# A change to a kernel

A Trainium2 kernel in raw Bass. Each change is traced through the code before it is run; then its result is given, and at the end why.

## The inputs

From the reference program:

~~~python
D_MODEL = 2048
BATCH = 1
SEQ = 256
DEPTH = 2
SSM_GROUP = 16
SSM_STATE = 64
SSM_GROUPS = D_MODEL // SSM_GROUP
HEAD_DIM = 128
N_HEADS = D_MODEL // HEAD_DIM
D_FF = 11 * D_MODEL // 4
CONV_WIDTH = 3
BLOCK_Q = 128
N_A_LAYERS = max(1, DEPTH // 2)
N_B_LAYERS = DEPTH - N_A_LAYERS
N_MOD = 6
NORM_EPS = 1e-6
STEP_MIN = 1e-3
STEP_MAX = 1e-1
FORGET_BIAS_MEAN = 3.0
kernel_name = "yoco_s5_fox_convffn_adaln"
~~~

The reference program's inputs, by name, type and shape:

~~~text
x: float32 [1, 256, 2048]
c: float32 [1, 2048]
mod_w: float32 [2, 2048, 12288]
mod_b: float32 [2, 12288]
norm_mix_g: float32 [2, 2048]
norm_ffn_g: float32 [2, 2048]
ssm_w_in: float32 [1, 2048, 2048]
ssm_log_step: float32 [1, 128]
ssm_a_re: float32 [1, 128, 64]
ssm_a_im: float32 [1, 128, 64]
ssm_b_re: float32 [1, 128, 64, 16]
ssm_b_im: float32 [1, 128, 64, 16]
ssm_c_re: float32 [1, 128, 16, 64]
ssm_c_im: float32 [1, 128, 16, 64]
ssm_d: float32 [1, 128, 16]
ssm_glu_w: float32 [1, 2048, 2048]
ssm_glu_b: float32 [1, 2048]
ssm_w_out: float32 [1, 2048, 2048]
kv_mod_w: float32 [2048, 4096]
kv_mod_b: float32 [4096]
kv_norm_g: float32 [2048]
kv_w: float32 [2048, 4112]
forget_b: float32 [16]
attn_w_q: float32 [1, 2048, 2048]
attn_w_out: float32 [1, 2048, 2048]
ffn_w_up: float32 [2, 2048, 11264]
ffn_conv_w: float32 [2, 3, 11264]
ffn_conv_b: float32 [2, 11264]
ffn_w_down: float32 [2, 5632, 2048]
final_norm_g: float32 [2048]
~~~

## The kernel

This version passes the check below. Parts that the changes do not touch are left out, as marked.

~~~python
from contextlib import ExitStack
import concourse.bass as bass
from concourse import mybir
F32 = mybir.dt.float32
F32R = mybir.dt.float32r
ALU = mybir.AluOpType
ACT = mybir.ActivationFunctionType
AX_X = mybir.AxisListType.X
P = 128
D = 2048
S = 256
KT = D // P
TB = S // P
FF = 11 * D // 4
FT = FF // P
HEADS = 16
GROUPS, STATE, GW = 128, 64, 16
# ... lines 18 to 21 left out
ROUND = 12582912.0
TWO_PI_1 = 6.28125
# ... lines 24 to 30 stand in the diff
GU = KT // UK
DU = FT // UK
SH_M0, SC_M0, G_M0, SH_F0, SC_F0, G_F0, SH_KV, SC_KV, SH_M1, SC_M1, G_M1, SH_F1, SC_F1, G_F1 = range(14)
U_IN = 0
U_GLU = U_IN + 2 * GU
U_OUT = U_GLU + 2 * GU
U_UP0 = U_OUT + 2 * GU
U_DOWN0 = U_UP0 + 11 * GU
U_K = U_DOWN0 + 2 * DU
U_V = U_K + 2 * GU
U_Q = U_V + 2 * GU
U_AO = U_Q + 2 * GU
U_UP1 = U_AO + 2 * GU
U_DOWN1 = U_UP1 + 11 * GU
U_END = U_DOWN1 + 2 * DU
XG = KT
XD0 = XG + 2 * GU + KT
XD1 = XD0 + 2 * DU + 3 * KT
# ... lines 49 to 59 stand in the diff
            emit(i * step, j)
def trunk(nc, x, c, mod_w, mod_b, norm_mix_g, norm_ffn_g, ssm_w_in, ssm_log_step, ssm_a_re, ssm_a_im,
# ... lines 62 to 65 left out
    with ctx:
        top = [16512]
        def sb(name, shape, dt=F32, at=None):
            n = 2 if dt == mybir.dt.bfloat16 else 4
            for d in shape[1:]:
                n *= d
            if at is None:
                at = top[0]
                top[0] += (n + 31) // 32 * 32
# ... lines 75 to 83 stand in the diff
        h = sb("h", [P, 2, KT, S], F32R)
        big_at = top[0]
        big = sb("big", [P, 3, KT, S])
        acc_at = top[0]
        mod_acc = sb("mod_acc", [P, D])
        ones = sb("ones", [P, P])
# ... lines 90 to 96 left out
        cT = sb("cT", [P, KT])
        half_pi = sb("half_pi", [P, 1])
        eps = sb("eps", [P, 1])
        scr_at = top[0]
# ... lines 101 to 103 left out
        def gain(n, kt=None):
            return gains[:, n * KT:(n + 1) * KT] if kt is None else gains[:, n * KT + kt:n * KT + kt + 1]
        u_t = big[:, 0]
# ... lines 107 to 109 left out
        ffg = sb("ffg", [P, 48, S], at=big_at)
# ... lines 111 to 122 left out
        prod = sb("prod", [P, 4, 2, S], at=scr_at)
        yb = sb("yb", [P, 2, S], at=scr_at + 8192)
# ... lines 125 to 130 stand in the diff
        fc = sb("fc", [P, 4, S], at=scr_at + 1536)
        fw_raw = sb("fw_raw", [P, KT, HEADS], at=scr_at + 5632)
# ... lines 133 to 135 left out
        att = sb("att", [P, 4, 384], at=scr_at + 5632)
        att_t = sb("att_t", [P, 2, 384], at=scr_at + 5632 + 6144)
# ... lines 138 to 144 stand in the diff
        x_loaded, nat_loaded, ab_loaded, bc_loaded, fw_loaded = (
            sem("x_loaded"), sem("nat_loaded"), sem("ab_loaded"), sem("bc_loaded"), sem("fw_loaded"))
        consts, silu_done, rest_loaded, b_loaded, c_loaded = (
            sem("consts"), sem("silu_done"), sem("rest_loaded"), sem("b_loaded"), sem("c_loaded"))
        prep_red, gs_done, fc_zero, iota_done, zhi_done, zlo_done, x_out, copied, f_act = (
            sem("prep_red"), sem("gs_done"), sem("fc_zero"), sem("iota_done"), sem("zhi_done"), sem("zlo_done"), sem("x_out"), sem("copied"), sem("f_act"))
        turned, turned_out = sem("turned"), sem("turned_out")
        prep_act, prep_dve, bar_done = sem("prep_act"), sem("prep_dve"), sem("bar_done")
# ... lines 153 to 159 stand in the diff
        s_sg, s_zg = sem("s_sg"), sem("s_zg")
        conv_act, conv_1, conv_2, silu_c, ffg_done = (
            sem("conv_act"), sem("conv_1"), sem("conv_2"), sem("silu_c"), sem("ffg_done"))
        fw_split, f_sum, f_evac, f_turn, f_step, f_cum, sel_done, mask_done = (
            sem(n) for n in ("fw_split", "f_sum", "f_evac", "f_turn", "f_step", "f_cum", "sel_done", "mask_done"))
        a_s, a_masked, a_max, a_neg, a_exp, a_rec, a_p, a_t, a_tc, a_o, a_ohi, a_olo = (
            sem(f"a_{n}") for n in ("s", "masked", "max", "neg", "exp", "rec", "p", "t", "tc", "o", "ohi", "olo"))
        o_scaled, o_turned, o_copied, stored = sem("o_scaled"), sem("o_turned"), sem("o_copied"), sem("stored")
        block = ctx.enter_context(nc.Block())
        def rows(w):
            return w.rearrange("(t p) n -> p t n", p=P)
        w_in_v, glu_v, w_out_v = rows(ssm_w_in[0]), rows(ssm_glu_w[0]), rows(ssm_w_out[0])
# ... lines 172 to 174 left out
        mod_v = [rows(mod_w[0]), rows(kv_mod_w), rows(mod_w[1])]
        def mod_section(s):
            return (0, s) if s < SH_KV else (1, s - SH_KV) if s < SH_M1 else (2, s - SH_M1)
# ... lines 178 to 191 stand in the diff
            def load_pair(wv, col, base, s=None):
                for g in range(2):
                    def one(k, j):
                        load_w(lambda r: wv[:, bass.ds(k * UK + (j * UK + r), 1), col + UC * g:col + UC * (g + 1)], base + GU * g + j, k)
                        if s is not None:
                            load_m(s, GU * g + j, k)
# ... lines 198 to 204 left out
            def load_down(layer, base, sections=None):
                for g in range(2):
                    def one(k, j, m):
                        load_w(lambda r: down_v[layer][:, bass.ds(k * UK + (j * UK + r), 1), UC * g:UC * (g + 1)], base + DU * g + j, k)
                        if m:
                            load_m(sections[g], j, k)
# ... lines 211 to 233 stand in the diff
                load_up(0, i + 1, U_UP0 + 16, i * 16, s=(SH_KV, i))
            with sp.Fori(0, 2) as i:
# ... lines 236 to 251 left out
        N_BATCH = 30
        @block.gpsimd
        def _(pool):
# ... lines 255 to 287 left out
            pool.wait_ge(turned_out, N_BATCH)
            s5(0)
            with pool.Fori(1, 8) as m:
# ... lines 291 to 296 stand in the diff
            pool.wait_ge(ffg_done, 11)
            pool.memset(fc[:, :, :], 0.0).then_inc(fc_zero, 1)
# ... lines 299 to 312 left out
        def _(act):
# ... lines 314 to 366 left out
                    turn_out(B_CT + 4 * n + b, c_t[:, n, 4 * b:4 * b + 4].rearrange("p t s -> p (t s)"), scale=(1.0, -1.0)[n])
            for n in range(2):
# ... lines 369 to 382 stand in the diff
                act.wait_ge(mod_ready, shift + 1)
                def one(k, j):
                    act.wait_ge(scaled, k + (KT * n + j + 1))
# ... lines 386 to 399 stand in the diff
                def f(g):
                    act.wait_ge(w_used, base + GU * (g + 1))
                    src = psum[:, 4 * g:4 * g + 4]
                    if len(dst(g).shape) == 4:
# ... lines 404 to 413 stand in the diff
                ge(act, s_prod, m * 8 + 2 * (q - 1))
                act.wait_ge(s_r, m * 4 + (q + 1))
# ... lines 416 to 420 left out
            def s5(m):
# ... lines 422 to 424 left out
                act.activation(u_t[:, bass.ds(m * 2, 2)], yb[:, :], ACT.Gelu_apprx_tanh).then_inc(s_g, 1)
            s5(0)
# ... lines 427 to 439 stand in the diff
                        t = 4 * b + j
                        act.activation(big[:, 1, 8 * g + t], psum[:, 4 * g + t // 2, S * (t % 2):S * (t % 2 + 1)], ACT.Sigmoid,
                                       bias=gain(GLUB, 8 * g + t)).then_inc(s_sg, 1)
                for b in range(2):
# ... lines 444 to 453 stand in the diff
                    act.wait_ge(w_used, g * GU + (up_base + GU))
                    for t in range(8):
                        tile = g * 4 + (t if t < 4 else t - 4 + FT)
                        a = act.activation(conv[:, t], psum[:, bank + t // 2, S * (t % 2):S * (t % 2 + 1)], ACT.Identity,
# ... lines 458 to 492 stand in the diff
            plain_pair(U_K, copy_out(U_K, 2, lambda g: big[:, 0, 8 * g:8 * g + 8].rearrange("p (b t) s -> p b (t s)", b=4)))
            plain_pair(U_V, copy_out(U_V, 4, lambda g: v_nat[:, :, UC * g:UC * g + UC].rearrange("p t (b n) -> p t b n", b=2)))
# ... lines 495 to 502 left out
            def heads(i):
# ... lines 504 to 509 left out
                for e in range(4):
                    act.wait_ge(a_t, i * 4 + (e + 1))
                    ge(act, a_o, i * 4 + (e - 1))
                    act.activation(att_t[:, e % 2], psum[:, 4 + e % 2, 0:384], ACT.Copy).then_inc(a_tc, 1)
# ... lines 514 to 516 left out
            def out_hi(i, e):
                act.wait_ge(a_o, i * 4 + (e + 1))
                act.activation(h[:, 0, bass.ds(i * 4 + e, 1)], psum[:, 6 + e % 2, 0:S].unsqueeze(1), ACT.Copy).then_inc(a_ohi, 1)
# ... lines 520 to 529 stand in the diff
        @block.vector
# ... lines 531 to 548 stand in the diff
                dve.tensor_tensor(modT[:, bass.ds(sdyn + s, 1)], psum[:, bank, 0:KT].unsqueeze(1),
# ... lines 550 to 567 stand in the diff
            mod_add(SH_M0, 1)
            RE, IM, DRE, DIM, MAG, TURN, SIN, COS, K1, K2, FR, FI = range(12)
            seen = [0]
            def pd(ins):
                ins.then_inc(prep_dve, 1)
# ... lines 573 to 623 left out
            for n, (a, b, op) in enumerate(((0, 1, ALU.subtract), (1, 0, ALU.add))):
                if n:
                    dve.wait_ge(bar_done, 4)
                dve.tensor_tensor(b_tmp[:, 0], b_raw[:, a], f_r, ALU.mult).then_inc(bar_done, 1)
                dve.tensor_tensor(b_tmp[:, 1], b_raw[:, b], f_i, ALU.mult).then_inc(bar_done, 1)
# ... lines 629 to 631 left out
                    dve.tensor_tensor(b_bar[r, n, :, g, :], b_tmp[r, 0], b_tmp[r, 1], op).then_inc(bar_done, 1)
                mod_add(SH_M0, 6 + n)
# ... lines 634 to 643 stand in the diff
                if sums is not None:
                    i, bank = sums
# ... lines 646 to 658 left out
                def scale_x(k, j):
                    dve.scalar_tensor_tensor(out=buf[:, bass.ds(k + j, 1)], in0=xT[:, bass.ds(k + j, 1)], scalar=gain_of(k + j),
                                             in1=rstd[:, :].unsqueeze(1), op0=ALU.mult, op1=ALU.mult).then_inc(scaled, 1)
                def rest(k, j):
                    dve.wait_ge(xhi_done, k + (XN[n] + j + 1))
                    dve.scalar_tensor_tensor(out=h[:, 1, bass.ds(k + j, 1)], in0=buf[:, bass.ds(k + j, 1)],
                                             scalar=modT[:, shift, bass.ds(k + j, 1)], in1=h[:, 0, bass.ds(k + j, 1)].bitcast(F32),
                                             op0=ALU.add, op1=ALU.subtract).then_inc(xlo_done, 1)
# ... lines 667 to 686 stand in the diff
                    dve.wait_ge(w_used, base + units * (g + 1))
                    dve.wait_ge(mod_ready, section + 1)
                    for t in range(8):
# ... lines 690 to 700 stand in the diff
                dve.wait_ge(s_v, m * 4 + (q + 1))
# ... lines 702 to 750 left out
            with dve.Fori(1, 8) as m:
                s5(m)
# ... lines 753 to 759 stand in the diff
                    dve.wait_ge(s_sg, t + 4)
                    dve.tensor_tensor(big[:, 1, t:t + 4], big[:, 1, t:t + 4], big[:, 0, t:t + 4], ALU.mult).then_inc(s_zg, 1)
                for b in range(2):
# ... lines 763 to 784 stand in the diff
                norm(n, sq, scale, shift, NF0 + layer, sums)
                def taps(g, bank):
                    for b in range(4):
                        dve.wait_ge(conv_act, g * 4 + (4 * gbase + b + 1))
                        for lag, tap, done in ((1, 1, conv_1), (2, 0, conv_2)):
                            if lag == 2:
                                dve.wait_ge(conv_1, g * 4 + (4 * gbase + b + 1))
                            for t in (2 * b, 2 * b + 1):
                                tile = g * 4 + (t if t < 4 else t - 4 + FT)
                                c0 = S * (t % 2)
                                ins = dve.scalar_tensor_tensor(
                                    out=conv[:, t, lag:], in0=psum[:, bank + b, c0:c0 + S - lag],
                                    scalar=convT[:, layer, tap, bass.ds(tile, 1)], in1=conv[:, t, lag:], op0=ALU.mult, op1=ALU.add)
# ... lines 798 to 836 stand in the diff
            pair(U_K, none, SC_F1)
            pair(U_V, none, G_F1)
            dve.wait_ge(f_sum, 1)
            dve.tensor_copy(f_nat[:, :, :], psum[:, 0, 0:TB * HEADS].rearrange("p (t n) -> p t n", t=TB)).then_inc(f_evac, 1)
            dve.wait_ge(f_turn, 1)
            dve.wait_ge(fc_zero, 1)
            dve.tensor_scalar(fc[0:HEADS, 0], psum[0:HEADS, 1, 0:S], fb[:, :], None, ALU.add).then_inc(f_step, 1)
# ... lines 844 to 855 left out
            def heads(i):
# ... lines 857 to 864 left out
                for e in range(4):
# ... lines 866 to 868 left out
                    for tb, (c0, c1) in enumerate(((0, P), (P, 3 * P))):
                        ins = dve.tensor_scalar(att[:, e, c0:c1], att[:, e, c0:c1], stat[:, 2, e, tb:tb + 1], None, ALU.mult)
                    ins.then_inc(a_p, 1)
                for e in range(4):
                    dve.wait_ge(a_ohi, i * 4 + (e + 1))
                    hd = bass.ds(i * 4 + e, 1)
                    dve.tensor_tensor(h[:, 1, hd], psum[:, 6 + e % 2, 0:S].unsqueeze(1), h[:, 0, hd].bitcast(F32),
                                      ALU.subtract).then_inc(a_olo, 1)
            dve.wait_ge(mask_done, 3)
            heads(0)
# ... lines 879 to 885 stand in the diff
            mm = lambda out, a, b, start=False: pe.matmul(out, a, b, start=start, stop=False, skip_group_check=True)
            def turn(b, blocks, ready=None):
                if ready is not None:
                    pe.wait_ge(*ready)
                ge(pe, turned_out, b - 7)
                c0 = 0
                for src in blocks:
                    n = src.shape[0]
                    ins = pe.transpose(psum[0:src.shape[1], b % 8, c0:c0 + n], src, ident[0:n, 0:n])
                    c0 += n
                ins.then_inc(turned, 1)
            def mod_sum(s, bank, sdyn=0):
                pe.wait_ge(mod_used, sdyn * KT + KT * (s + 1))
                for kt in range(KT):
                    ins = mm(psum[:, bank, kt:kt + 1], mod_acc[:, P * kt:P * (kt + 1)], ones[:, 0:1], kt == 0)
# ... lines 901 to 916 left out
                                            for i in range(4)], (bar_done, 4 * n + 4))
# ... lines 918 to 934 stand in the diff
                        c0 = k * UC + P * t
                        wh, wl = w_hi[:, sl, c0:c0 + P], w_lo[:, sl, c0:c0 + P]
                        acc = psum[:, bank + t // 2, S * (t % 2):S * (t % 2 + 1)]
                        mm(acc, wh, x_hi, first and k == 0 and t % 2 == 0)
# ... lines 939 to 964 stand in the diff
                b = 4 + 2 * (q % 2)
                ge(pe, s_rotm, m * 4 + (q - 1))
                n = m * 2 + q // 2
                for part in range(2):
                    for e in range(2):
                        r = slice(32 * (2 * (q % 2) + e), 32 * (2 * (q % 2) + e) + 32)
                        ins = mm(psum[:, b + e, S * part:S * (part + 1)], b_t[r, part, n], u_t[r, n], part == 0)
                ins.then_inc(s_bu, 1)
            def outputs(m, q):
# ... lines 974 to 976 left out
                for half in range(2):
                    pe.wait_ge(s_prod, m * 8 + (2 * q + half + 1))
                    for e in range(2):
                        r = slice(32 * (2 * (q % 2) + e), 32 * (2 * (q % 2) + e) + 32)
                        for i in range(2):
                            ins = mm(psum[r, q // 2, 0:S], c_t[:, half, n, r], prod[:, 2 * half + i, e],
                                     half == 0 and i == 0)
                    ins.then_inc(s_y, 1)
# ... lines 985 to 990 left out
            pe.wait_ge(copied, 2)
# ... lines 992 to 1009 stand in the diff
                        h_group(up_base + GU * g, 4 * g, dyn=p * 16)
                    if sections:
                        mod_sum(sections[0], 0, p)
# ... lines 1013 to 1030 stand in the diff
                        acc = [psum[:, bank + 2 * tb + e] for e in range(2)]
                        wh, wl = ([w[:, sl, k * UC + 512 * e:k * UC + 512 * (e + 1)] for e in range(2)] for w in (w_hi, w_lo))
# ... lines 1033 to 1036 left out
                        for e in range(2):
                            ins = mm(acc[e], x_lo, wh[e])
# ... lines 1039 to 1058 left out
            def heads(i):
# ... lines 1060 to 1071 left out
                def turn_p(e):
                    pe.wait_ge(a_p, i * 4 + (e + 1))
                    ge(pe, a_tc, i * 4 + (e - 1))
                    for b in range(3):
                        ins = pe.transpose(psum[:, 4 + e % 2, P * b:P * (b + 1)], att[:, e, P * b:P * (b + 1)], ident[:, :])
# ... lines 1077 to 1088 left out
            pe.wait_ge(copied, 8)
            pe.wait_ge(sel_done, 2)
# ... lines 1091 to 1099 stand in the diff
                for j in range(4):
                    ins = pe.transpose(psum[:, b % 4, P * j:P * (j + 1)], big[:, 0, 4 * (b % 4) + j, P * (b // 4):P * (b // 4 + 1)],
                                       ident[:, :])
                ins.then_inc(o_turned, 1)
# ... lines 1104 to 1122 left out
~~~

## The check

Each version is built for the chip and then run in the instruction-level simulator with its race detector on. The run must end, and the outputs must be finite and agree with the reference within bounds. A version can fail by a data race, a semaphore race, a deadlock, NaN or inf, wrong values, a read of memory that it has not written, or a refusal by the build. The simulator fills memory that was never written with NaN and refuses most reads of bytes that still belong to an earlier tile.

## Change 1, to the kernel above

~~~diff
--- before.py
+++ after.py
@@ -24,7 +24,7 @@
 TWO_PI_2 = 0.0019340515136718750
 TWO_PI_3 = 2 * PI - TWO_PI_1 - TWO_PI_2
 MASKED = -1.0e30
-NRAW, NSPLIT, NMOD = 4, 2, 2
+NW, NMOD, LEAD = 4, 2, 3
 UK = 2
 UC = 1024
 WF = UK * UC
@@ -49,11 +49,15 @@
 XN = (0, XG + 2 * GU, XD0 + 2 * DU, XD0 + 2 * DU + KT, XD0 + 2 * DU + 2 * KT)
 BANK_DOWN = (0, 4)
 PREP_DVE = 22
+FIRST = 2 * KT
 def flat(ap):
     return ap.rearrange("p a n -> p (a n)")
 def ge(eng, sem, value):
     if not (isinstance(value, int) and value <= 0):
         eng.wait_ge(sem, value)
+def ring(slots, i):
+    t = (12 if slots == 2 else 0) + 2 * (i % slots)
+    return slice(t, t + 2)
 def steps(eng, n, step, emit):
     with eng.Fori(0, n // step) as i:
         for j in range(step):
@@ -75,9 +79,11 @@
             return nc.alloc_sbuf_tensor_at(name, shape, dt, offset=at)
         def sem(name):
             return ctx.enter_context(nc.semaphore(name))
-        w_raw = sb("w_raw", [P, NRAW, WF])
-        w_hi = sb("w_hi", [P, NSPLIT, WF], F32R)
-        w_lo = sb("w_lo", [P, NSPLIT, WF], F32R)
+        raw_at = top[0]
+        w_raw = sb("w_raw", [P, NW, WF])
+        w_lo = sb("w_lo", [P, NW, WF], F32R, at=raw_at)
+        w_hi = sb("w_hi", [P, NW, WF], F32R)
+        first = sb("first", [P, NW, 2, D], at=raw_at)
         m_raw = sb("m_raw", [P, NMOD, D])
         xT = sb("xT", [P, KT, S])
         h_at = top[0]
@@ -125,6 +131,7 @@
         arg = sb("arg", [P, 2, 2, S], at=scr_at + 10240)
         prm = sb("prm", [P, 4, ST], at=scr_at + 14336)
         iota = sb("iota", [P, S], at=scr_at + 15360)
+        sqb = sb("sqb", [P, 8, S], at=scr_at + 8192)
         conv = sb("conv", [P, 8, S], at=scr_at)
         sel = sb("sel", [P, HEADS, P], at=acc_at)
         mask = sb("mask", [P, 384], at=scr_at)
@@ -138,7 +145,7 @@
         stat = sb("stat", [P, 3, 4, TB], at=scr_at + 5632 + 6144 + 3072)
         fb = sb("fb", [HEADS, 1], at=scr_at + 5632 + 6144 + 3072 + 96)
         psum = ctx.enter_context(nc.psum_tensor("psum_all", [P, 8, 512], F32))
-        w_full = [sem(f"w_full{i}") for i in range(NRAW)]
+        w_full = [sem(f"w_full{i}") for i in range(NW)]
         m_full = [sem(f"m_full{i}") for i in range(NMOD)]
         hi_done, lo_done, w_used = sem("hi_done"), sem("lo_done"), sem("w_used")
         mod_used, acc_ready, sum_ready, mod_ready = sem("mod_used"), sem("acc_ready"), sem("sum_ready"), sem("mod_ready")
@@ -153,7 +160,8 @@
         c_zero = sem("c_zero")
         sq_done, ss_done, r_done, scaled, xhi_done, xlo_done = (
             sem("sq_done"), sem("ss_done"), sem("r_done"), sem("scaled"), sem("xhi_done"), sem("xlo_done"))
-        evac = sem("evac")
+        ss_half = sem("ss_half")
+        first_full = [sem(f"first_full{i}") for i in range(NW)]
         s_v, s_k, s_r, s_abs, s_tab, s_bu = (sem(n) for n in ("s_v", "s_k", "s_r", "s_abs", "s_tab", "s_bu"))
         s_rotm, s_rota, s_z, s_prod, s_y, s_yd, s_g = (
             sem(n) for n in ("s_rotm", "s_rota", "s_z", "s_prod", "s_y", "s_yd", "s_g"))
@@ -178,14 +186,16 @@
         @block.sync
         def _(sp):
             def load_w(src, st, dyn=0):
-                if st >= NRAW:
-                    sp.wait_ge(lo_done, dyn + (st - NRAW + 1))
+                if st < NW:
+                    sp.wait_ge(mod_used, FIRST - 2 * (NW - 1 - st // 2))
+                else:
+                    sp.wait_ge(w_used, dyn + (st - NW + 1))
                 for k in range(UK):
-                    sp.dma_start(w_raw[:, st % NRAW, UC * k:UC * (k + 1)], src(k)).then_inc(w_full[st % NRAW], 16)
+                    sp.dma_start(w_raw[:, st % NW, UC * k:UC * (k + 1)], src(k)).then_inc(w_full[st % NW], 16)
             def load_m(s, kt, dyn=0, sdyn=0):
                 t, ms = mod_section(s)
                 st = KT * s + kt
-                if st >= NMOD:
+                if not (isinstance(sdyn, int) and isinstance(dyn, int)) or st >= FIRST + NMOD:
                     sp.wait_ge(mod_used, sdyn * KT + dyn + (st - NMOD + 1))
                 src = mod_v[t][:, bass.ds(dyn + kt, 1), bass.ds(sdyn * D + ms * D, D)]
                 sp.dma_start(m_raw[:, st % NMOD], src).then_inc(m_full[st % NMOD], 16)
@@ -211,23 +221,23 @@
                     steps(sp, KT, 4, lambda k, j: one(k, j, sections is not None))
                     for j in range(KT, DU):
                         one(0, j, False)
-            for kt in range(NMOD):
-                load_m(SH_M0, kt)
-            steps(sp, KT - NMOD, 2, lambda k, j: load_m(SH_M0, NMOD + j, k))
-            steps(sp, KT, 2, lambda k, j: load_m(SC_M0, j, k))
+            for n in range(FIRST // 2):
+                s, kt = n // (KT // 2), 2 * n % KT
+                ge(sp, mod_used, 2 * (n - NW + 1))
+                sp.dma_start(first[:, n % NW],
+                             mod_v[0][:, kt:kt + 2, D * s:D * (s + 1)]).then_inc(first_full[n % NW], 16)
             for j in range(2 * GU):
                 k, g = j % GU, j // GU
                 load_w(lambda r: w_in_v[:, UK * k + r, UC * g:UC * g + UC], U_IN + j)
-            for j in range(NRAW):
+            for j in range(NW):
                 load_w(lambda r: glu_v[:, UK * j + r, 0:UC], U_GLU + j)
-            steps(sp, KT, 2, lambda k, j: load_m(G_M0, j, k))
-            for j in range(NRAW, GU):
-                load_w(lambda r: glu_v[:, UK * j + r, 0:UC], U_GLU + j)
-            def glu_half(k, j):
-                load_w(lambda r: glu_v[:, bass.ds(k * UK + (j * UK + r), 1), UC:2 * UC], U_GLU + GU + j, k)
-                for e in range(2):
-                    load_m(SH_F0, 2 * j + e, k * 2)
-            steps(sp, GU, 4, glu_half)
+            for j in range(NMOD):
+                load_m(G_M0, j)
+            steps(sp, KT - NMOD, 2, lambda k, j: load_m(G_M0, NMOD + j, k))
+            for j in range(2 * GU):
+                if j >= NW:
+                    load_w(lambda r: glu_v[:, UK * (j % GU) + r, UC * (j // GU):UC * (j // GU + 1)], U_GLU + j)
+                load_m(SH_F0, j)
             load_pair(w_out_v, 0, U_OUT, SC_F0)
             load_up(0, 0, U_UP0, 0, s=(G_F0, 0))
             with sp.Fori(0, 2) as i:
@@ -291,6 +301,7 @@
                 s5(m)
             def gate(g, base):
                 pool.wait_ge(silu_c, g + (base + 1))
+                pool.wait_ge(conv_2, g * 4 + (4 * base + 4))
                 pool.tensor_tensor(ffg[:, bass.ds(g * 4, 4)], conv[:, 0:4], conv[:, 4:8], ALU.mult).then_inc(ffg_done, 1)
             with pool.Fori(0, 11) as g:
                 gate(g, 0)
@@ -369,14 +380,17 @@
                 for b in range(4):
                     turn_out(B_BT + 4 * n + b, b_t[:, n, 4 * b:4 * b + 4].rearrange("p t s -> p (t s)"))
             def hi(st, dyn=0):
-                act.wait_ge(w_full[st % NRAW], dyn * (16 * UK // NRAW) + 16 * UK * (st // NRAW + 1))
-                ge(act, w_used, dyn + (st - NSPLIT + 1))
-                act.activation(w_hi[:, st % NSPLIT], w_raw[:, st % NRAW], ACT.Copy).then_inc(hi_done, 1)
-            def squares(buf, ready):
-                act.wait_ge(*ready)
+                act.wait_ge(w_full[st % NW], dyn * (16 * UK // NW) + 16 * UK * (st // NW + 1))
+                if st < NW:
+                    act.wait_ge(mod_used, FIRST - 2 * (1 - st // 2))
+                act.activation(w_hi[:, st % NW], w_raw[:, st % NW], ACT.Copy).then_inc(hi_done, 1)
+            def squares(i, g):
+                if g:
+                    act.wait_ge(ss_half, i)
                 for b in range(4):
-                    act.activation(buf[:, 4 * b:4 * b + 4], xT[:, 4 * b:4 * b + 4], ACT.Square).then_inc(sq_done, 1)
-            def root(i, bank=7):
+                    act.wait_ge(x_out, KT * (i - 1) + 8 * g + 2 * b + 2)
+                    act.activation(sqb[:, 2 * b:2 * b + 2], xT[:, 8 * g + 2 * b:8 * g + 2 * b + 2], ACT.Square).then_inc(sq_done, 1)
+            def root(i, bank):
                 act.wait_ge(ss_done, i + 1)
                 act.activation(rstd[:, :], psum[:, bank, 0:S], ACT.Sqrt, scale=1.0 / D, bias=eps[:, :]).then_inc(r_done, 1)
             def norm_hi(buf, shift, n):
@@ -386,14 +400,14 @@
                     act.activation(h[:, 0, bass.ds(k + j, 1)], buf[:, bass.ds(k + j, 1)], ACT.Identity,
                                    bias=modT[:, shift, bass.ds(k + j, 1)]).then_inc(xhi_done, 1)
                 steps(act, KT, 4, one)
-            def ring_hi(src, unit0, i, k=0, t0=None):
-                ge(act, w_used, k + (unit0 + i - 1))
+            def ring_hi(src, unit0, i, slots, k=0, t0=None):
+                ge(act, w_used, k + (unit0 + i - slots + 1))
                 t = 2 * i if t0 is None else t0
-                act.activation(h[:, 0, 12 + 2 * (i % 2):14 + 2 * (i % 2)], src[:, bass.ds(k * 2 + t, 2)], ACT.Copy).then_inc(xhi_done, 1)
+                act.activation(h[:, 0, ring(slots, i)], src[:, bass.ds(k * 2 + t, 2)], ACT.Copy).then_inc(xhi_done, 1)
             def plain_pair(base, evac_out=None):
                 for g in range(2):
                     for j in range(GU):
-                        hi(base + GU * g + j + 2)
+                        hi(base + GU * g + j + LEAD)
                     if evac_out is not None:
                         evac_out(g)
             def copy_out(base, count, dst, scale=1.0):
@@ -404,10 +418,12 @@
                         src = src.rearrange("p (t b) n -> p t b n", t=TB)
                     act.activation(dst(g), src, ACT.Copy, scale=scale).then_inc(copied, 1)
                 return f
-            squares(big[:, 0], (turned_out, N_BATCH))
-            hi(U_IN)
-            hi(U_IN + 1)
-            root(0)
+            act.wait_ge(turned_out, N_BATCH)
+            for b in range(8):
+                act.activation(big[:, 0, 2 * b:2 * b + 2], xT[:, 2 * b:2 * b + 2], ACT.Square).then_inc(sq_done, 1)
+            for j in range(LEAD):
+                hi(U_IN + j)
+            root(0, 7)
             norm_hi(big[:, 0], SH_M0, 0)
             plain_pair(U_IN, copy_out(U_IN, 0, lambda g: u_t[:, 8 * g:8 * g + 8].rearrange("p (b t) s -> p b (t s)", b=4)))
             def tables(m, q):
@@ -427,13 +443,13 @@
             with act.Fori(1, 8) as m:
                 s5(m)
             for i in range(2):
-                ring_hi(u_t, U_GLU, i)
+                ring_hi(u_t, U_GLU, i, 2)
             for g in range(2):
                 for j in range(GU):
                     i = GU * g + j + 2
-                    hi(U_GLU + i)
+                    hi(U_GLU + i + LEAD - 2)
                     if i < 2 * GU:
-                        ring_hi(u_t, U_GLU, i, t0=2 * (i % GU))
+                        ring_hi(u_t, U_GLU, i, 2, t0=2 * (i % GU))
                 act.wait_ge(w_used, U_GLU + GU * (g + 1))
                 for b in range(2):
                     for j in range(4):
@@ -444,10 +460,9 @@
                     act.wait_ge(s_zg, 2 * g + b + 1)
                     t = 8 * g + 4 * b
                     act.activation(h[:, 0, t:t + 4], big[:, 1, t:t + 4], ACT.Copy).then_inc(zhi_done, 1)
-            plain_pair(U_OUT)
-            def ffn(layer, n, buf, sq, shift, up_base, down_base, gbase, ready):
-                squares(sq, ready)
-                root(1 if n == 1 else 3)
+            plain_pair(U_OUT, lambda g: squares(1, g))
+            def ffn(layer, n, sq, shift, up_base, down_base, gbase, n_sum):
+                root(n_sum - 1, 3)
                 norm_hi(sq, shift, n)
                 def taps(g, bank):
                     ge(act, ffg_done, g + gbase)
@@ -458,35 +473,35 @@
                                            scale=convT[:, layer, 2, bass.ds(tile, 1)], bias=convT[:, layer, 3, bass.ds(tile, 1)])
                         if t % 2:
                             a.then_inc(conv_act, 1)
-                    act.wait_ge(conv_2, g * 4 + (4 * gbase + 4))
+                    act.wait_ge(conv_2, g * 4 + (4 * gbase + 2))
                     act.activation(conv[:, 0:4], conv[:, 0:4], ACT.Silu).then_inc(silu_c, 1)
                 with act.Fori(0, 5) as p:
                     for g in range(2):
                         for j in range(GU):
-                            hi(up_base + GU * g + j + 2, p * 16)
+                            hi(up_base + GU * g + j + LEAD, p * 16)
                         taps(p * 2 + g, 4 * g)
-                for j in range(GU):
-                    hi(up_base + 10 * GU + j + 2)
+                for j in range(GU - LEAD):
+                    hi(up_base + 10 * GU + j + LEAD)
+                act.wait_ge(ffg_done, gbase + 2)
+                for i in range(LEAD):
+                    hi(down_base + i)
+                    ring_hi(ffg, down_base, i, 4)
                 taps(10, 0)
                 act.wait_ge(ffg_done, gbase + 11)
-                for i in range(2):
-                    ring_hi(ffg, down_base, i)
+                def down(i, k=0):
+                    if down_base + i < U_END:
+                        hi(down_base + i, k)
+                    if i < 2 * DU:
+                        ring_hi(ffg, down_base, i, 4, k, t0=2 * (i % DU))
                 for g in range(2):
-                    def one(k, j):
-                        i = DU * g + 2 + j
-                        hi(down_base + i, k)
-                        ring_hi(ffg, down_base, i, k, t0=4 + 2 * j)
-                    steps(act, DU - 2, 4, one)
-                    for i in (DU * (g + 1), DU * (g + 1) + 1):
-                        if down_base + i < U_END:
-                            hi(down_base + i)
-                        if g == 0:
-                            ring_hi(ffg, down_base, i, t0=2 * (i - DU))
-            ffn(0, 1, None, big[:, 2], SH_F0, U_UP0, U_DOWN0, 0, (x_out, 2))
-            squares(big[:, 0], (x_out, 4))
+                    steps(act, 16, 4, lambda k, j: down(DU * g + LEAD + j, k))
+                    for j in range(16 + LEAD, DU + LEAD):
+                        down(DU * g + j)
+                    squares(n_sum, g)
+            ffn(0, 1, big[:, 2], SH_F0, U_UP0, U_DOWN0, 0, 2)
             act.dma_start(fw_raw[:, :, :], kv_v[:, :, 2 * D:2 * D + HEADS]).then_inc(fw_loaded, 16)
             act.dma_start(fb[:, :], forget_b.rearrange("(h a) -> h a", a=1)).then_inc(fw_loaded, 16)
-            root(2)
+            root(2, 7)
             norm_hi(big[:, 0], SH_KV, 2)
             act.wait_ge(fw_loaded, 32)
             act.activation(fw_hi[:, :, :], fw_raw[:, :, :], ACT.Copy).then_inc(fw_split, 1)
@@ -520,10 +535,9 @@
             heads(0)
             with act.Fori(1, 4) as i:
                 heads(i)
-            plain_pair(U_AO)
-            ffn(1, 4, None, big[:, 2], SH_F1, U_UP1, U_DOWN1, 11, (x_out, 6))
-            squares(big[:, 0], (x_out, 8))
-            root(4)
+            plain_pair(U_AO, lambda g: squares(3, g))
+            ffn(1, 4, big[:, 2], SH_F1, U_UP1, U_DOWN1, 11, 4)
+            root(4, 7)
             for b in range(8):
                 act.wait_ge(o_turned, b + 1)
                 act.activation(out_nat[:, b // 4, 512 * (b % 4):512 * (b % 4 + 1)], psum[:, b % 4, :], ACT.Copy).then_inc(o_copied, 1)
@@ -531,18 +545,23 @@
         def _(dve):
             def lo(st, dyn=0):
                 dve.wait_ge(hi_done, dyn + (st + 1))
-                ge(dve, w_used, dyn + (st - NSPLIT + 1))
-                dve.tensor_tensor(w_lo[:, st % NSPLIT], w_raw[:, st % NRAW], w_hi[:, st % NSPLIT].bitcast(F32),
+                dve.tensor_tensor(w_lo[:, st % NW], w_raw[:, st % NW], w_hi[:, st % NW].bitcast(F32),
                                   ALU.subtract).then_inc(lo_done, 1)
             def mod_add(s, kt, dyn=0, sdyn=0):
                 st = KT * s + kt
-                dve.wait_ge(m_full[st % NMOD], sdyn * 128 + dyn * 8 + 16 * (st // NMOD + 1))
+                if s < 2:
+                    n = st // 2
+                    dve.wait_ge(first_full[n % NW], dyn * 2 + 16 * (n // NW + 1))
+                    block = first[:, n % NW, kt % 2]
+                else:
+                    dve.wait_ge(m_full[st % NMOD], sdyn * 128 + dyn * 8 + 16 * ((st - FIRST) // NMOD + 1))
+                    block = m_raw[:, st % NMOD]
                 if isinstance(dyn, int) and kt == 0:
                     ge(dve, sum_ready, sdyn + s)
-                    dve.tensor_scalar(mod_acc[:, :], m_raw[:, 0], cT[:, 0:1], None, ALU.mult).then_inc(mod_used, 1)
+                    dve.tensor_scalar(mod_acc[:, :], block, cT[:, 0:1], None, ALU.mult).then_inc(mod_used, 1)
                     return
                 dve.wait_ge(mod_used, sdyn * KT + dyn + st)
-                dve.scalar_tensor_tensor(out=mod_acc[:, :], in0=m_raw[:, st % NMOD], scalar=cT[:, bass.ds(dyn + kt, 1)],
+                dve.scalar_tensor_tensor(out=mod_acc[:, :], in0=block, scalar=cT[:, bass.ds(dyn + kt, 1)],
                                          in1=mod_acc[:, :], op0=ALU.mult, op1=ALU.add).then_inc(mod_used, 1)
             def mod_out(s, bank, sdyn=0):
                 dve.wait_ge(sum_ready, sdyn + (s + 1))
@@ -550,18 +569,18 @@
                                   mod_bias[:, bass.ds(sdyn * KT + s * KT, KT)].unsqueeze(1), ALU.add).then_inc(mod_ready, 1)
             def pair(base, evac, s=None, dyn=0, sdyn=0):
                 if s is not None:
-                    mod_add(s, 0, 0, sdyn)
-                    mod_add(s, 1, 0, sdyn)
-                for j in range(2, 2 * GU):
+                    for j in range(LEAD):
+                        mod_add(s, j, 0, sdyn)
+                for j in range(LEAD, 2 * GU):
                     lo(base + j, dyn)
-                    if j == GU + 1:
+                    if j == GU + LEAD - 1:
                         evac(0)
                     if s is not None:
                         mod_add(s, j, 0, sdyn)
-                lo(base + 2 * GU, dyn)
+                for j in range(LEAD):
+                    lo(base + 2 * GU + j, dyn)
                 if s is not None:
                     mod_out(s, 0, sdyn)
-                lo(base + 2 * GU + 1, dyn)
                 evac(1)
             dve.wait_ge(turned_out, B_C + 1)
             mod_add(SH_M0, 0)
@@ -634,10 +653,10 @@
             dve.wait_ge(consts, 5)
             dve.tensor_tensor_scan(out=iota[:, :], data0=iota[:, :], data1=iota[:, :], initial=0.0, op0=ALU.mult,
                                    op1=ALU.add).then_inc(iota_done, 1)
-            steps(dve, KT // 2, 2, lambda k, j: mod_add(SH_M0, KT // 2 + j, k))
-            mod_add(SC_M0, 0)
-            mod_add(SC_M0, 1)
-            steps(dve, KT - 2, 2, lambda k, j: mod_add(SC_M0, 2 + j, k))
+            for kt in range(KT // 2, KT):
+                mod_add(SH_M0, kt)
+            for kt in range(KT):
+                mod_add(SC_M0, kt)
             mod_out(SH_M0, 0)
             mod_out(SC_M0, 1)
             def norm(n, buf, scale, shift, g, sums=None, free=None):
@@ -667,20 +686,19 @@
                 if scale is None:
                     steps(dve, KT, 4, scale_x)
                     return
-                for j in range(4):
+                for j in range(2):
                     scale_x(0, j)
-                with dve.Fori(0, 3) as i:
-                    for j in range(4):
-                        scale_x(i * 4, j + 4)
-                    for j in range(4):
-                        rest(i * 4, j)
-                for j in range(4):
-                    rest(12, j)
-            def ring_lo(src, i, count, unit0, k=0, t0=None):
+                with dve.Fori(0, KT // 2 - 1) as i:
+                    for j in range(2):
+                        scale_x(i * 2, j + 2)
+                    for j in range(2):
+                        rest(i * 2, j)
+                for j in range(2):
+                    rest(KT - 2, j)
+            def ring_lo(src, i, count, slots, k=0, t0=None):
                 dve.wait_ge(xhi_done, k + (count + i + 1))
-                ge(dve, w_used, k + (unit0 + i - 1))
                 t = 2 * i if t0 is None else t0
-                r = slice(12 + 2 * (i % 2), 14 + 2 * (i % 2))
+                r = ring(slots, i)
                 dve.tensor_tensor(h[:, 1, r], src[:, bass.ds(k * 2 + t, 2)], h[:, 0, r].bitcast(F32), ALU.subtract).then_inc(xlo_done, 1)
             def add_to_x(base, units, section, banks=(0, 4)):
                 def f(g):
@@ -690,11 +708,11 @@
                         ins = dve.scalar_tensor_tensor(out=xT[:, 8 * g + t], in0=psum[:, banks[g] + t // 2, S * (t % 2):S * (t % 2 + 1)],
                                                        scalar=modT[:, section, 8 * g + t:8 * g + t + 1], in1=xT[:, 8 * g + t],
                                                        op0=ALU.mult, op1=ALU.add)
-                    ins.then_inc(x_out, 1)
+                        ins.then_inc(x_out, 1)
                 return f
             none = lambda g: None
-            lo(U_IN)
-            lo(U_IN + 1)
+            for j in range(LEAD):
+                lo(U_IN + j)
             norm(0, big[:, 0], SC_M0, SH_M0, NM0, (0, 7))
             pair(U_IN, none)
             def round_arg(m, q):
@@ -753,7 +771,7 @@
             for i in range(2):
                 if i == 0:
                     dve.wait_ge(s_g, 8)
-                ring_lo(u_t, i, XG, U_GLU)
+                ring_lo(u_t, i, XG, 2)
             def sigmoid_gate(g):
                 for b in range(2):
                     t = 8 * g + 4 * b
@@ -763,22 +781,18 @@
                     t = 8 * g + 4 * b
                     dve.wait_ge(zhi_done, 2 * g + b + 1)
                     dve.tensor_tensor(h[:, 1, t:t + 4], big[:, 1, t:t + 4], h[:, 0, t:t + 4].bitcast(F32), ALU.subtract).then_inc(zlo_done, 1)
-            for j in range(2, GU + 2):
+            mod_out(G_M0, 4)
+            for j in range(LEAD):
+                mod_add(SH_F0, j)
+            for j in range(LEAD, 2 * GU + LEAD):
                 lo(U_GLU + j)
-                ring_lo(u_t, j, XG, U_GLU, t0=2 * (j % GU))
-                if j == GU:
-                    mod_out(G_M0, 0 + 4)
-            sigmoid_gate(0)
-            for j in range(GU + 2, 2 * GU):
-                for e in range(2):
-                    mod_add(SH_F0, 2 * (j - GU - 2) + e)
-                lo(U_GLU + j)
-                ring_lo(u_t, j, XG, U_GLU, t0=2 * (j % GU))
-            for e in range(4):
-                mod_add(SH_F0, 2 * (GU - 2) + e)
-            lo(U_OUT)
+                if j - 1 < 2 * GU:
+                    ring_lo(u_t, j - 1, XG, 2, t0=2 * ((j - 1) % GU))
+                if j == GU + LEAD - 1:
+                    sigmoid_gate(0)
+                if j < 2 * GU:
+                    mod_add(SH_F0, j)
             mod_out(SH_F0, 0)
-            lo(U_OUT + 1)
             sigmoid_gate(1)
             pair(U_OUT, add_to_x(U_OUT, GU, G_M0), SC_F0)
             def ffn(layer, n, sq, scale, shift, gate_s, sums, up_base, down_base, gbase, count, sections):
@@ -798,39 +812,36 @@
                             ins.then_inc(done, 1)
                 with dve.Fori(0, 5) as p:
                     pair(up_base, lambda g: taps(p * 2 + g, 4 * g), G_F0 if sections else None, p * 16, p)
-                for j in range(2, GU + 2):
+                for j in range(LEAD, GU):
                     lo(up_base + 10 * GU + j)
+                for i in range(LEAD):
+                    lo(down_base + i)
+                    ring_lo(ffg, i, count, 4)
                 taps(10, 0)
-                dve.wait_ge(ffg_done, gbase + 11)
-                for i in range(2):
-                    ring_lo(ffg, i, count, down_base)
                 out = add_to_x(down_base, DU, gate_s, (4, 0))
                 for g in range(2):
                     s = sections[g] if sections else None
-                    def one(k, j, with_m):
-                        i = DU * g + 2 + j
-                        lo(down_base + i, k)
-                        ring_lo(ffg, i, count, down_base, k, t0=4 + 2 * j)
-                        if with_m:
-                            mod_add(s, 2 + j, k)
+                    def down(i, k=0, block=None):
+                        if down_base + i < U_END:
+                            lo(down_base + i, k)
+                        if i < 2 * DU:
+                            ring_lo(ffg, i, count, 4, k, t0=2 * (i % DU))
+                        if block is not None:
+                            mod_add(s, block, k)
+                    if s is None:
+                        steps(dve, 16, 4, lambda k, j: down(DU * g + LEAD + j, k))
+                    else:
+                        for j in range(LEAD):
+                            mod_add(s, j)
+                        steps(dve, 12, 4, lambda k, j: down(DU * g + LEAD + j, k, LEAD + j))
+                        for j in range(12 + LEAD, 16 + LEAD):
+                            down(DU * g + j, 0, j if j < KT else None)
+                    for j in range(16 + LEAD, DU + LEAD):
+                        down(DU * g + j)
                     if s is not None:
-                        mod_add(s, 0)
-                        mod_add(s, 1)
-                        steps(dve, 12, 4, lambda k, j: one(k, j, True))
-                        for j in range(12, DU - 2):
-                            one(0, j, j < KT - 2)
-                    else:
-                        steps(dve, DU - 2, 4, lambda k, j: one(k, j, False))
-                    for e in range(2):
-                        i = DU * (g + 1) + e
-                        if e and s is not None:
-                            mod_out(s, BANK_DOWN[g])
-                        if down_base + i < U_END:
-                            lo(down_base + i)
-                        if g == 0:
-                            ring_lo(ffg, i, count, down_base, t0=2 * (i - DU))
+                        mod_out(s, BANK_DOWN[g])
                     out(g)
-            ffn(0, 1, big[:, 2], SC_F0, SH_F0, G_F0, (1, 7), U_UP0, U_DOWN0, 0, XD0, (G_M1, SH_F1))
+            ffn(0, 1, big[:, 2], SC_F0, SH_F0, G_F0, (1, 3), U_UP0, U_DOWN0, 0, XD0, (G_M1, SH_F1))
             norm(2, big[:, 0], SC_KV, SH_KV, NKV, (2, 7))
             dve.wait_ge(fw_split, 1)
             dve.tensor_tensor(fw_lo[:, :, :], fw_raw[:, :, :], fw_hi[:, :, :].bitcast(F32), ALU.subtract).then_inc(fw_split, 1)
@@ -879,7 +890,7 @@
             with dve.Fori(1, 4) as i:
                 heads(i)
             pair(U_AO, add_to_x(U_AO, GU, G_M1))
-            ffn(1, 4, big[:, 2], SC_F1, SH_F1, G_F1, (3, 7), U_UP1, U_DOWN1, 11, XD1, None)
+            ffn(1, 4, big[:, 2], SC_F1, SH_F1, G_F1, (3, 3), U_UP1, U_DOWN1, 11, XD1, None)
             norm(5, big[:, 0], None, None, NFIN, (4, 7))
         @block.tensor
         def _(pe):
@@ -918,17 +929,17 @@
             pe.wait_ge(turned_out, N_BATCH)
             mod_sum(SH_M0, 0)
             mod_sum(SC_M0, 1)
-            def sums(i, buf, bank):
-                for kt in range(KT):
-                    if kt % 4 == 0:
-                        pe.wait_ge(sq_done, 4 * i + kt // 4 + 1)
-                    ins = mm(psum[:, bank, 0:S], ones[:, :], buf[:, kt], kt == 0)
-                ins.then_inc(ss_done, 1)
+            def sums(i, g, buf, bank):
+                for kt in range(8):
+                    if kt % 2 == 0:
+                        pe.wait_ge(sq_done, 8 * i + 4 * g + kt // 2 + 1)
+                    ins = mm(psum[:, bank, 0:S], ones[:, :], buf[:, kt], g == 0 and kt == 0)
+                ins.then_inc(ss_done if g else ss_half, 1)
             def unit(st, dyn, bank, xt, x_ready, first=False):
                 pe.wait_ge(lo_done, dyn + (st + 1))
                 for sem_, value in x_ready:
                     pe.wait_ge(sem_, value)
-                sl = st % NSPLIT
+                sl = st % NW
                 for k in range(UK):
                     x_hi, x_lo = xt(k)
                     for t in range(8):
@@ -939,26 +950,32 @@
                         mm(acc, wh, x_lo)
                         ins = mm(acc, wl, x_hi)
                 ins.then_inc(w_used, 1)
-            def group(base, n, bank, xt, ready, dyn=0):
+            def group(base, n, bank, xt, ready, dyn=0, n_sum=None):
                 def one(k, j, first=False):
                     unit(base + j, dyn + k, bank, lambda r: xt(k, j, r), ready(k, j), first)
-                one(0, 0, True)
-                one(0, 1)
-                with pe.Fori(0, n // 2 - 1) as i:
-                    for j in range(2):
-                        one(i * 2, 2 + j)
-            def h_group(base, bank, dyn=0, made=None):
+                for j in range(NW):
+                    one(0, j, j == 0)
+                if n_sum is not None:
+                    sums(*n_sum)
+                if n >= 3 * NW:
+                    with pe.Fori(0, n // NW - 1) as i:
+                        for j in range(NW):
+                            one(i * NW, NW + j)
+                for j in range(n // NW * NW if n >= 3 * NW else NW, n):
+                    one(0, j)
+            def h_group(base, bank, dyn=0, made=None, n_sum=None):
                 group(base, GU, bank, lambda k, j, r: [flat(h[:, n, bass.ds(k * UK + (j * UK + r), 1)]) for n in range(2)],
-                      lambda k, j: [(made[0], k * UK + (made[1] + UK * (j + 1)))] if made else [], dyn)
-            def h_pair(base, made=None):
+                      lambda k, j: [(made[0], k * UK + (made[1] + UK * (j + 1)))] if made else [], dyn, n_sum)
+            def h_pair(base, made=None, n_sum=None):
                 h_group(base, 0, made=made)
-                h_group(base + GU, 4)
-            def ring_group(stage, first_unit, n, bank, count):
+                h_group(base + GU, 4, n_sum=n_sum)
+            def ring_group(stage, first_unit, n, bank, count, slots, n_sum=None):
                 def tiles(k, j, r):
-                    t = 12 + 2 * ((first_unit + j) % 2) + r
+                    t = ring(slots, first_unit + j).start + r
                     return h[:, 0, t], h[:, 1, t]
-                group(stage + first_unit, n, bank, tiles, lambda k, j: [(xlo_done, k + (count + first_unit + j + 1))])
-            sums(0, big[:, 0], 7)
+                group(stage + first_unit, n, bank, tiles, lambda k, j: [(xlo_done, k + (count + first_unit + j + 1))], n_sum=n_sum)
+            for g in range(2):
+                sums(0, g, big[:, 0, 8 * g:8 * g + 8], 7)
             pe.wait_ge(mod_ready, 2)
             h_pair(U_IN, (xlo_done, XN[0]))
             def inputs(m, q):
@@ -992,18 +1009,18 @@
             for m in range(8):
                 s5(m)
             pe.wait_ge(s_yd, 16)
-            ring_group(U_GLU, 0, GU, 0, XG)
             mod_sum(G_M0, 4)
+            ring_group(U_GLU, 0, GU, 0, XG, 2)
             pe.wait_ge(mod_ready, G_M0 + 1)
-            ring_group(U_GLU, GU, GU, 4, XG)
+            ring_group(U_GLU, GU, GU, 4, XG, 2)
             mod_sum(SH_F0, 0)
             pe.wait_ge(mod_ready, SH_F0 + 1)
             pe.wait_ge(zlo_done, 4)
-            h_pair(U_OUT)
+            h_pair(U_OUT, n_sum=(1, 0, sqb, 3))
             mod_sum(SC_F0, 0)
             pe.wait_ge(mod_ready, SC_F0 + 1)
-            def ffn(i, sq, up_base, down_base, x0, count, sections):
-                sums(i, sq, 7)
+            sums(1, 1, sqb, 3)
+            def ffn(n_sum, up_base, down_base, x0, count, sections):
                 pe.wait_ge(xlo_done, x0 + KT)
                 with pe.Fori(0, 5) as p:
                     for g in range(2):
@@ -1013,18 +1030,18 @@
                         pe.wait_ge(mod_ready, p + (sections[0] + 1))
                 h_group(up_base + 10 * GU, 0)
                 for g in range(2):
-                    ring_group(down_base, DU * g, DU, 4 * (1 - g), count)
+                    ring_group(down_base, DU * g, DU, 4 * (1 - g), count, 4, (n_sum, 0, sqb, 7) if g else None)
                     if sections:
                         mod_sum(sections[1 + g], BANK_DOWN[g])
                         pe.wait_ge(mod_ready, sections[1 + g] + 1)
-            ffn(1, big[:, 2], U_UP0, U_DOWN0, XN[1], XD0, (G_F0, G_M1, SH_F1))
-            sums(2, big[:, 0], 7)
+                sums(n_sum, 1, sqb, 7)
+            ffn(2, U_UP0, U_DOWN0, XN[1], XD0, (G_F0, G_M1, SH_F1))
             h_pair(U_K, (xlo_done, XN[2]))
             mod_sum(SC_F1, 0)
             pe.wait_ge(mod_ready, SC_F1 + 1)
             def v_unit(st, bank, kt, first=False):
                 pe.wait_ge(lo_done, st + 1)
-                sl = st % NSPLIT
+                sl = st % NW
                 for k in range(UK):
                     for tb in range(TB):
                         x_hi, x_lo = (h[:, n, kt + k, P * tb:P * (tb + 1)] for n in range(2))
@@ -1091,9 +1108,9 @@
             pe.wait_ge(f_cum, 1)
             for i in range(4):
                 heads(i)
-            h_pair(U_AO, (a_olo, 0))
-            ffn(3, big[:, 2], U_UP1, U_DOWN1, XN[4], XD1, None)
-            sums(4, big[:, 0], 7)
+            h_pair(U_AO, (a_olo, 0), (3, 0, sqb, 3))
+            sums(3, 1, sqb, 3)
+            ffn(4, U_UP1, U_DOWN1, XN[4], XD1, None)
             pe.wait_ge(scaled, 6 * KT)
             for b in range(8):
                 ge(pe, o_copied, b - 3)
~~~

### Trace

1. The diff, hunk by hunk.
- Constants: NW=4, NMOD=2, LEAD=3, FIRST=32; `ring(slots, i)` picks h tiles 12..15 or 0..7.
- SBUF: `w_lo` shares `w_raw`, `w_hi` has 4 slots, `first` covers both, and `sqb` sits at `scr_at + 8192`.
- Semaphores: `first_full` and `ss_half` are new, `evac` goes.
- SP: section 0/1 loads go through `first`; new waits in `load_w` and `load_m`; G_M0, GLU and SH_F0 are reordered.
- Pool: `gate` gains a `conv_2` wait.
- ACT: `hi`, `squares`, `root`, the rings, GLU, `ffn` and the tails change.
- DVE: `lo`, `mod_add`, `pair`, norm lead 2, `ring_lo`, `x_out` per tile, GLU and down loops.
- PE: half sums in banks 3 and 7, groups by NW, rings of 4.

2. Space. Before: 32768+16384+16384 = 65536 bytes. After: 32768+32768 = 65536. `first` is 4*2*2048*4 = 65536 bytes, exactly both buffers. No growth.

3. Does a weight load overwrite a `first` slot still in use? Slot 0 holds `w_raw` slots 0 and 1; its last pair is n=12, blocks 24 and 25. `FIRST - 2 * (NW - 1 - st // 2)` gives 26 for st 0,1 and 28 for st 2,3. For `w_hi`, `FIRST - 2 * (1 - st // 2)` gives 30 and 32, matching n=14 and n=15. The refill wait at n=4 is mod_used 2. All are exact.

4. Slot reuse without w_used waits on ACT and DVE. `load_w` for st=4 waits w_used 1, so `w_full` carries that order to `hi(4)`, and `hi_done` carries it to `lo(4)`. The in-place subtract reads and writes the same elements in the same order. The down loops step k by 4, which is NW, so slots stay static there. `dyn * 8` matches 32 per slot per four units.

5. `m_full`: G_M0 block 0 is st 32, giving 16*((32-32)//2+1)=16, its first load. st 34 waits mod_used 33. One section adds 8 loads per slot, 128. This agrees.

6. GLU for deadlock. DVE takes `lo(U_GLU + j)`, `ring_lo(j-1)`, `mod_add(SH_F0, j)`. SP issues weight j, then SH_F0 block j, the latter waiting mod_used 47+j, that is block j-2. Weight j therefore needs only work before `lo(j)`. PE now does `mod_sum(G_M0, 4)` before the ring, so `mod_out(G_M0, 4)` before the DVE loop can proceed. `pair(U_IN)` covers lo 16..18. No cycle appears.

7. Does the down ring overwrite h tiles the last up group still reads? `ring(4, 0)` is tiles 0,1; `ring_hi` waits w_used `down_base - 3` = 133, so unit 132, five units into the group starting at 128, is complete. i=1 waits 134, i=2 waits 135. Tiles 0..5 are free. ffg tiles 0..5 are covered by `ffg_done, gbase + 2`; later ones by `gbase + 11`.

8. PSUM bank 3 in `sums(1, 0, sqb, 3)`. Its first matmul waits sq_done 9, which needs only x tiles 0,1, while DVE still has to read tiles 6,7 from bank 3. Can it clobber them? PE first runs units U_OUT+8..+11. Unit +11 needs `lo(base + 11)`, which DVE places after `evac(0)` at j=10. The VectorE queue is FIFO, so the reads precede it. In the down phase bank 7 belongs to group 0; unit 25 needs `lo` 25, which follows `out(0)`. Closed.

9. `ss_half` looks one short. `sums(0, 0, ...)` already raises it to 1, and `squares(1, 1)` waits for 1 although `sums(1, 0)` gives 2. Can the second half overwrite `sqb` during the first half's reads? `squares(1, 1)` also waits x_out 10, from DVE `evac(1)`, which waits w_used 48. PE issues units U_OUT+12..+15 after `sums(1, 0)`, and the Trainium skill's tensor engine page says matmuls complete in program order. The x_out chain supplies the order. The same chain holds for i=2,3,4.

10. What else lives in `sqb`? It is [8,256] fp32, 8192 bytes, so scr_at+8192 to scr_at+16384. `yb`, `arg`, `prm` and `iota` belong to the finished S5 phase. `att` and `att_t` come after root 2. `fb` is at 5632+6144+3072+96 = 14944. Offset inside `sqb` is 14944-8192 = 6752: tile 6 (6144..7167), element 152, partitions 0..15. They overlap.

11. When is `fb` written? ACT's `ffn(0, ...)` now ends with `squares(n_sum, g)` for n_sum=2, g=1. Its b=3 activation writes `sqb[:, 6:8]`, raising sq_done to 24. The next ACT lines are `act.dma_start(fw_raw...)`, `act.dma_start(fb[:, :], ...)`, and only afterwards `root(2, 7)`, which waits ss_done 3. Neither DMA has a wait. PE's `sums(2, 1, sqb, 7)` waits sq_done 24 and reads `sqb[:, 6]` through `buf[:, kt]`, kt=6.

12. Does anything order them? The DMA raises only `fw_loaded`, which PE's sum does not wait on. ACT has not waited for ss_done or its own sq_done before issuing. The Trainium skill's PSUM page distinguishes sequencer dispatch from engine completion; a DMA needing its own engine's earlier results must be preceded by a semaphore wait or an explicit drain. Thus the 4-byte write on 16 partitions is unordered against PE's read, and against the activation's write. Formerly these squares lay in `big[:, 0]`, so the overlap is new.

13. Does `fw_raw` collide too? It is at 5632..6656, below `sqb`, inside `conv`. Its conv users finished before x_out 32, which `squares(2, 1)` awaited. That one is ordered. The `fw_hi` and `fw_lo` placements are left out; `fw_hi` is written after ss_done 3.

14. Remaining items. Roots 1 and 3 read bank 3, roots 2 and 4 bank 7, matching the sums. Intervening `mod_sum` calls use banks 0 and 4, so the accumulation bits in 3 and 7 survive. The norm lead of 2 gives no cycle, because `norm_hi` needs only tile k+j scaled.

15. Forecast: ordering holds through the first layer's down projection. Then the `fb` DMA meets `sqb` tile 6 while PE's sum has yet to read it, with no semaphore between. The missing order exists on every schedule, so a data race should be reported before any wrong norm or forget bias is compared.

Verdict before the run: it fails with a data race (chance of passing: 4 in 100).

### Result

The version read memory that it had not written, or went out of bounds.

~~~text
RuntimeError: Attempt to read data for sbuf tensor sqb_91 (id: 48) accessed memory that's potentially conflicting with
  - fb_103 (line 79, 
~~~

## Trying a fix

Steps 10 to 12 found it: `sqb_91` is the buffer `sums(2, 1, sqb, 7)` reads, and `fb_103` is the forget bias landing in tile 6. The message is cut after "line 79". The repair must hold the `fb` DMA until `ss_done` reaches 3.

~~~diff
--- before.py
+++ after.py
@@ -501,6 +501,6 @@
             ffn(0, 1, big[:, 2], SH_F0, U_UP0, U_DOWN0, 0, 2)
             act.dma_start(fw_raw[:, :, :], kv_v[:, :, 2 * D:2 * D + HEADS]).then_inc(fw_loaded, 16)
+            root(2, 7)
             act.dma_start(fb[:, :], forget_b.rearrange("(h a) -> h a", a=1)).then_inc(fw_loaded, 16)
-            root(2, 7)
             norm_hi(big[:, 0], SH_KV, 2)
             act.wait_ge(fw_loaded, 32)
~~~

`root(2, 7)` waits for `ss_done` 3, raised by the last matmul that reads `sqb`; that matmul itself waited for the squares. The DMA then follows both. `fw_loaded` still reaches 32, and the sum does not need `fb`, so no cycle forms. Space is unchanged. The second layer now runs for the first time: its `sqb` over `att` is ordered through `x_out`, but the left-out V loop and forget-gate placements could hide another fault. Chance of passing: 80 in 100.

The patched version passed the check.

The patched version passed, so the check found none of the faults that the forecast feared in the left-out V loop and the forget-gate placements; it was not run on a chip. Holding the DMA was one repair, not the only one: placing `fb` on bytes outside `sqb` that nothing else uses then would also remove the overlap. The patch cures the fault by ordering the `fb` load after the sum's reads. It gives up that load's overlap with the last squares and their sum; `fw_raw` may still load early, since it lies below `sqb`. The run tested no other hunk alone.

## Why change 1 failed

The deciding rule is the check's own: most reads of bytes that hold another tile's data are refused, as this one was. The exact internal order at the refusal is not printed; likely the `fb` write was already registered when PE read.

In the earlier passing kernel these squares lay in `big[:, 0]`, and `conv` ends at `scr_at` + 8192, below `fb`.

A chip is exposed as well: nothing orders the DMA against the read, so `forget_b` values could enter the sum for token 152. If the DMA landed before the square was written, the square would replace the forget bias instead. Neither was run on a chip.

The trace in hindsight. Steps 10 to 12 reached the exact pair, byte and missing wait, and the patched version bears them out. Step 15 went wrong in the symptom: "a data race should be reported before any wrong norm or forget bias is compared". It assumed that an unordered write and read must surface as a race report. It never asked which name owned the bytes when PE read them.

The printed code shows two separate allocations over the same bytes, with the `fb` DMA issued after the `sqb` write in ACT's order and held by no wait for the `sqb` read. The check states that most reads of bytes that still belong to an earlier tile are refused, so this access could break that rule as well as the race rule. That made the refusal a live candidate that needed weighing; the printed material does not say which detector acts first.

To carry over. When a buffer moves into shared scratch, list every differently named tensor over its new bytes and look for a write, by a DMA or an engine, that can reach one before the last read of the other. If such a write can come between a write and a read under the other name, weigh the refusal of another tile's bytes beside a race report.
